# A change to a kernel

A Trainium2 kernel in raw Bass. Each change is traced through the code before it is run; then its result is given, and at the end why.

## The inputs

From the reference program:

~~~python
D_MODEL = 1024
BATCH = 1
SEQ = 1024
DEPTH = 1
HEAD_DIM = 64
H_GROUP = D_MODEL // 128
W_GROUP = H_GROUP * HEAD_DIM
N_GROUPS = 3
D_MIX = N_GROUPS * W_GROUP
D_IN = N_GROUPS * 4 * W_GROUP + H_GROUP
CHUNK = 64
N_LEFT_CHUNKS = 8
BAND = (N_LEFT_CHUNKS + 1) * CHUNK
REL_CLIP = 128
Q_BLOCK = 128
EPS = 1e-6
kernel_name = "hymba_style_sb_chunk_fox_hybrid"
_drawn_inputs = setup_inputs
def setup_inputs(seed: int = 0) -> dict:
    key = jax.random.key(seed)
    ks = jax.random.split(key, 10)
    f32 = jnp.float32
    x = jax.random.normal(ks[0], (BATCH, SEQ, D_MODEL), f32)
    norm_g = 1.0 + 0.02 * jax.random.normal(ks[1], (DEPTH, D_MODEL), f32)
    w_in = jax.random.normal(ks[2], (DEPTH, D_MODEL, D_IN), f32) * D_MODEL ** -0.5
    b_forget = 3.0 + 0.5 * jax.random.normal(ks[3], (DEPTH, H_GROUP), f32)
    q_norm_ch = 1.0 + 0.02 * jax.random.normal(ks[4], (DEPTH, HEAD_DIM), f32)
    k_norm_ch = 1.0 + 0.02 * jax.random.normal(ks[5], (DEPTH, HEAD_DIM), f32)
    q_norm_fox = 1.0 + 0.02 * jax.random.normal(ks[6], (DEPTH, HEAD_DIM), f32)
    k_norm_fox = 1.0 + 0.02 * jax.random.normal(ks[7], (DEPTH, HEAD_DIM), f32)
    rel_bias = 0.5 * jax.random.normal(ks[8], (DEPTH, H_GROUP, 2 * REL_CLIP + 1), f32)
    w_out = jax.random.normal(ks[9], (DEPTH, D_MIX, D_MODEL), f32) * D_MIX ** -0.5
    return {"x": x, "norm_g": norm_g, "w_in": w_in, "b_forget": b_forget,
            "q_norm_ch": q_norm_ch, "k_norm_ch": k_norm_ch,
            "q_norm_fox": q_norm_fox, "k_norm_fox": k_norm_fox,
            "rel_bias": rel_bias, "w_out": w_out}
def setup_inputs(seed=0):
    import zlib
    import numpy as np
    out = dict(_drawn_inputs(seed))
    spreads = {}
    factors = {'norm_g': 6.671,
     'q_norm_ch': 8.0,
     'k_norm_ch': 8.0,
     'q_norm_fox': 8.0,
     'k_norm_fox': 8.0,
     'rel_bias': 3.834}
    for name, (base, spread) in spreads.items():
        noise = np.random.default_rng([zlib.crc32(name.encode()), seed]).standard_normal(out[name].shape)
        drawn = base * np.exp(spread * noise) if base else spread * noise
        out[name] = __import__('jax').numpy.asarray(drawn.astype(out[name].dtype))
    for name, factor in factors.items():
        out[name] = (out[name] * factor).astype(out[name].dtype)
    return out
~~~

## The kernel

This version passes the check below. Parts that the changes do not touch are left out, as marked.

~~~python
from contextlib import ExitStack
import numpy as np
import concourse.bass as bass
from concourse import mybir
F32 = mybir.dt.float32
F32R = mybir.dt.float32r
ALU = mybir.AluOpType
ACT = mybir.ActivationFunctionType
AX = mybir.AxisListType
P = 128
SEQ = 1024
DM = 1024
HD = 64
HG = 8
WG = HG * HD
NGROUP = 3
DMIX = NGROUP * WG
RELW = 257
CHUNK = 64
WIN = 5
EPS = 1e-6
BIG_NEG = -1e30
KT = DM // P
TT = SEQ // P
MT = DMIX // P
PAIRS = NGROUP * HG // 2
PPG = HG // 2
NB = PAIRS * 2 * TT
HALF = 512
RING = 3
REVW = P * WIN + P
# ... lines 32 to 38 left out
def score_parts(n):
    k0, nb = window(n)
# ... lines 41 to 44 left out
    return off, [(off, k0 * P, HALF - off), (HALF, k0 * P + HALF - off, w + off - HALF)]
def chunks(n):
    nb = window(n)[1]
    return [(c, min(4, nb - c)) for c in range(0, nb, 4)]
CHUNK0 = [0]
# ... lines 50 to 61 stand in the diff
        if n < NB and j + 1 < PAIRS:
            at, end = UNIT0[r], UNIT0[r + 1]
            while at < end:
                t, k = divmod(at, KT)
                k1 = min(KT, k + end - at)
# ... lines 67 to 76 left out
        if n >= 3:
            steps.append(("fold", n - 3))
        if 1 <= n < NB + 1:
            steps.append(("turn", n - 1))
        for p in parts[1:]:
# ... lines 82 to 98 stand in the diff
    for t in range(TT):
        if t + 1 < TT:
            steps.append(("mixed", t + 1))
        steps.append(("out", t))
    return steps
# ... lines 104 to 106 left out
PLAN = plan()
# ... lines 108 to 118 left out
    return 0
TURN0, HI0 = {}, {}
_t = _h = 0
for _s in PLAN:
# ... lines 123 to 130 stand in the diff
    return PAIRS * KT + 2 * step[2]
def build(nc, x, norm_g, w_in, b_forget, q_norm_ch, k_norm_ch, q_norm_fox, k_norm_fox, rel_bias, w_out, out):
    decay_d = nc.dram_tensor("decay_scratch", (HG, SEQ), F32).ap()
    rev_d = nc.dram_tensor("bias_scratch", (HG, REVW), F32).ap()
    skew_d = nc.dram_tensor("skew_scratch", (HG, P, REVW), F32).ap()
    mix_d = nc.dram_tensor("mixed_scratch", (SEQ, DMIX), F32).ap()
    with ExitStack() as ctx:
        def sb(name, shape, dt=F32):
            return ctx.enter_context(nc.sbuf_tensor(name, shape, dt))
        def sem(name):
            return ctx.enter_context(nc.semaphore(name))
        big = sb("big", [P, 2 * MT * DM], F32R)
        hT = [big[:, i * KT * SEQ:(i + 1) * KT * SEQ].rearrange("p (k s) -> p k s", k=KT) for i in range(2)]
# ... lines 144 to 147 left out
        wraw = sb("wraw", [P, 3, HALF])
        raw = sb("raw", [P, TT, HALF])
        stack = sb("stack", [P, 2, 3, SEQ], F32R)
        vst = sb("vst", [P, 2, TT, P], F32R)
        qks = sb("qks", [P, 2, TT, 2, HD])
        gate = sb("gate", [P, 2, TT, HD])
        zbuf = sb("zbuf", [P, 2, SEQ])
        rbuf = sb("rbuf", [P, 2, SEQ + 1])
        bias = sb("bias", [P, 2, SEQ])
        pt = sb("pt", [P, RING, 4, 2, P], F32R)
        mo = sb("mo", [P, 2, TT, HD])
        ident = sb("ident", [P, P])
        identr = sb("identr", [P, P], F32R)
        foldm = sb("foldm", [P, HD])
# ... lines 162 to 168 stand in the diff
        ms = sb("ms", [P, 32])
        rs = sb("rs", [P, 32])
        mhalf = sb("mhalf", [P, 32])
        bf = sb("bf", [HG, 1])
        psS = ctx.enter_context(nc.psum_tensor("psS", [P, 2, 2 * HALF], F32))
        psT = ctx.enter_context(nc.psum_tensor("psT", [P, 2, HALF], F32))
        psO = ctx.enter_context(nc.psum_tensor("psO", [P, HALF], F32))
        psP = ctx.enter_context(nc.psum_tensor("psP", [P, HALF], F32))
        mixin = raw[:, :, :].rearrange("p a b -> p (a b)")
        mixT = [[stack[:, i, :, :].rearrange("p a b -> p (a b)")[:, q * DMIX:(q + 1) * DMIX] for q in range(2)]
# ... lines 179 to 185 stand in the diff
        s_xn = sem("s_xn")
        s_wld = [sem(f"s_wld{i}") for i in range(3)]
        s_whi = sem("s_whi")
        s_wlo = sem("s_wlo")
        s_turn = sem("s_turn")
        s_hi = sem("s_hi")
        s_evac = sem("s_evac")
        s_proj = sem("s_proj")
        s_wk = sem("s_wk")
        s_raw = sem("s_raw")
# ... lines 196 to 206 stand in the diff
        s_rem = sem("s_rem")
        s_w = sem("s_w")
        s_z = sem("s_z")
        s_nm = sem("s_nm")
# ... lines 211 to 216 left out
        s_bias = [sem("s_bias0"), sem("s_bias1")]
        s_corner = sem("s_corner")
        s_f = sem("s_f")
        s_fd = sem("s_fd")
        s_fa = sem("s_fa")
        s_sp = sem("s_sp")
        s_wf = sem("s_wf")
        s_scr = sem("s_scr")
        s_skew = sem("s_skew")
        s_rev = sem("s_rev")
        s_revd = sem("s_revd")
        s_out = [sem("s_out0"), sem("s_out1")]
        s_mx = [sem("s_mx0"), sem("s_mx1")]
# ... lines 230 to 240 stand in the diff
            return raw[:, 4 * u:4 * u + 4, (4 * s + f) * HD:(4 * s + f + 1) * HD]
        def nslot(n):
            a = 2 * TT * PPG
            return min(n, a), max(0, n - a)
        def last_turn(step):
            return TURN0[step] + turns_of(step)
        def bias_loads(n):
            return n // (2 * TT) - PPG + 1
# ... lines 249 to 264 stand in the diff
                    sp.wait_ge(s_mo[t // 2 + 1], 16 * PAIRS)
                if t >= 2:
                    sp.wait_ge(s_turn, last_turn(("mixed", t - 2)))
                sp.dma_start(mixin[:, (t % 2) * DMIX:(t % 2 + 1) * DMIX],
                             mix_d[t * P:(t + 1) * P, :]).then_inc(s_mx[t % 2], 16)
                if t < 2:
                    sp.wait_ge(s_turn, last_turn(("turn", NB - 2 + t)))
                else:
                    sp.wait_ge(s_res, t - 1)
                sp.dma_start(zbuf[:, t % 2, :], x[0, t * P:(t + 1) * P, :]).then_inc(s_xr[t % 2], 16)
            def load_weights(c):
                if c < PAIRS * KT:
                    j, k = divmod(c, KT)
                    g, jj = divmod(j, PPG)
                    src = w_in[0, k * P:(k + 1) * P, g * 4 * WG:(g + 1) * 4 * WG].rearrange(
                        "p (f c) -> p f c", f=4)[:, :, jj * P:(jj + 1) * P]
                    dst = wraw[:, c % 3, :].rearrange("p (f c) -> p f c", f=4)
                elif c < PAIRS * KT + 2 * MT:
                    k, i = divmod(c - PAIRS * KT, 2)
                    src = w_out[0, k * P:(k + 1) * P, i * HALF:(i + 1) * HALF]
# ... lines 285 to 305 stand in the diff
                        sp.dma_start(skew_d[h], rev_d[h:h + 1, :].broadcast_to([P, REVW])).then_inc(s_skew, 16)
                    sp.wait_ge(s_fd, 4)
                    sp.dma_start(decay_d, f_rows[0]).then_inc(s_scr, 16)
                if step[0] in ("weights", "wout"):
                    for i in range(1 if step[0] == "weights" else 2):
                        load_weights(wchunk(step) + i + 3)
                if step[0] == "heads" and step[1] >= PPG and step[3] == 0:
                    _, j, s, _ = step
                    if j == PPG and s == 0:
                        sp.wait_ge(s_skew, 16 * HG)
# ... lines 316 to 319 left out
                    if j // PPG == 1:
                        src = bass.AP(skew_d[head].tensor, head * P * REVW + P - 1, [[REVW - 1, P], [1, P * WIN]])
# ... lines 322 to 340 left out
            for o in s_out:
                sp.wait_ge(o, 16 * (TT // 2))
        @block.gpsimd
        def _(pool):
            nc.gpsimd.memset(ident[:, :], 0.0).then_inc(s_const, 1)
            nc.gpsimd.memset(foldm[:, :], 0.0).then_inc(s_const, 1)
            nc.gpsimd.memset(bias[:, 0, 0:386], 0.0).then_inc(s_const, 1)
            nc.gpsimd.memset(mhalf[:, :], -0.5).then_inc(s_const, 1)
            nc.gpsimd.memset(rbuf[:, :, SEQ:SEQ + 1], 1.0).then_inc(s_const, 1)
# ... lines 350 to 364 stand in the diff
                                            ALU.pow).then_inc(s_rs, 1)
                if step[0] == "stats":
                    _, j, u = step
# ... lines 368 to 413 stand in the diff
                    act.wait_ge(s_fd, 3)
                    nc.scalar.activation(f_rows[2], f_rows[1], ACT.Abs).then_inc(s_fa, 1)
                    act.wait_ge(s_fa, 2)
                    nc.scalar.activation(f_rows[2], f_rows[2], ACT.Exp, scale=-1.0).then_inc(s_fa, 1)
                    act.wait_ge(s_fa, 3)
                    nc.scalar.activation(f_rows[3], f_rows[2], ACT.Ln, bias=1.0).then_inc(s_fa, 1)
                if kind in ("weights", "wout"):
                    for i in range(1 if kind == "weights" else 2):
                        c = wchunk(step) + i
                        if kind == "weights":
                            dst = by_head(wpair[0][:, step[2], :])
                            src = wraw[:, c % 3, :].rearrange("p (f h c) -> p f h c", f=4, h=2)
                            if step[1]:
                                act.wait_ge(s_wk, KT * (step[1] - 1) + step[2] + 1)
                        else:
                            dst = wo[0][:, step[2], i * HALF:(i + 1) * HALF]
                            src = wraw[:, c % 3, :]
                            if step[2] == 0:
                                act.wait_ge(s_wk, KT * PAIRS)
                        act.wait_ge(s_wld[c % 3], 16 * (c // 3 + 1))
                        nc.scalar.activation(dst, src, ACT.Copy).then_inc(s_whi, 1)
                if kind == "raw":
                    _, j, t = step
                    i = j * TT + t
                    if t < TT - 1:
                        act.wait_ge(s_proj, j * (TT - 1) + t + 1)
# ... lines 440 to 459 stand in the diff
                if kind == "heads":
                    _, j, s, u = step
                    g = j // PPG
                    m = TURN0[step]
                    cols = slice(u * HALF, (u + 1) * HALF)
# ... lines 465 to 470 stand in the diff
                    nc.scalar.activation(stack[0:HD, s, 1, cols], psT[HD:P, m % 2, :], ACT.Copy,
# ... lines 472 to 488 stand in the diff
                    w = window(n)[1] * P
                    src = psS[:, n % 2, off:off + w]
                    q = n % 4
                    if group(n) == 0:
                        if n >= 2:
                            act.wait_ge(s_turn, last_turn(("turn", n - 2)))
                        act.wait_ge(s_scores, n + 1)
                        nc.scalar.activation(zbuf[:, n % 2, 0:w], src, ACT.Sigmoid)
                        nc.scalar.activation(rbuf[:, n % 2, 0:w], src, ACT.Sigmoid, scale=-1.0).then_inc(s_sig, 1)
                    else:
                        act.wait_ge(s_nm, nslot(n)[1] + 1)
                        if n >= 4 + 2 * TT * PPG:
                            act.wait_ge(s_rd, nslot(n)[1] - 3)
                        nc.scalar.activation(zbuf[:, n % 2, 0:w], zbuf[:, n % 2, 0:w], ACT.Exp,
                                             bias=small[:, q, 1:2], accum_out=small[:, q, 2:3]).then_inc(s_exp, 1)
# ... lines 504 to 518 left out
                if kind == "mixed":
# ... lines 520 to 524 left out
                    for u in range(MT // 4):
                        m = TURN0[step] + u
                        act.wait_ge(s_turn, m + 1)
                        nc.scalar.activation(mixT[t % 2][0][:, u * HALF:(u + 1) * HALF], psT[:, m % 2, :],
                                             ACT.Copy).then_inc(s_hi, 1)
        @block.vector
        def _(dve):
            nc.vector.memset(gain[0:HD, 0:1], HD ** -0.5)
            nc.vector.memset(gain[HD:P, 0:1], 1.0).then_inc(s_revd, 1)
            dve.wait_ge(s_gain, 6 * 16)
# ... lines 535 to 563 stand in the diff
                    dve.wait_ge(s_f, 1)
                    nc.vector.tensor_scalar(f_rows[1], psS[0:HG, 0, :], bf[:, 0:1], -1.0, ALU.add,
                                            ALU.mult).then_inc(s_fd, 1)
                    dve.wait_ge(s_fa, 4)
                    nc.vector.scalar_tensor_tensor(out=f_rows[2], in0=f_rows[1], scalar=0.0, in1=f_rows[3],
                                                   op0=ALU.max, op1=ALU.add).then_inc(s_sp, 1)
                    dve.wait_ge(s_sp, 1)
                    nc.vector.tensor_tensor_scan(out=f_rows[0], data0=f_rows[2], data1=f_rows[2], initial=0.0,
                                                 op0=ALU.add, op1=ALU.bypass).then_inc(s_fd, 1)
                if kind in ("weights", "wout"):
                    for i in range(1 if kind == "weights" else 2):
                        c = wchunk(step) + i
                        if kind == "weights":
                            hi, lo = (by_head(w[:, step[2], :]) for w in wpair)
                            src = wraw[:, c % 3, :].rearrange("p (f h c) -> p f h c", f=4, h=2)
                        else:
                            hi, lo = (w[:, step[2], i * HALF:(i + 1) * HALF] for w in wo)
                            src = wraw[:, c % 3, :]
                        dve.wait_ge(s_whi, c + 1)
                        nc.vector.tensor_tensor(lo, src, hi.bitcast(F32), ALU.subtract).then_inc(s_wlo, 1)
                if kind == "stats":
                    _, j, u = step
                    i = 2 * (j - PPG) + u
                    half = ms[:, 16 * u:16 * u + 16]
                    dve.wait_ge(s_sq, i + 1)
                    for s in range(2):
                        ins = nc.vector.tensor_reduce(half[:, 8 * s:8 * s + 8], qks[:, s, 4 * u:4 * u + 4, :, :].rearrange(
                            "p t f c -> p (t f) c"), AX.X, ALU.add)
# ... lines 592 to 610 stand in the diff
                        in1=stack[0:HD, s, 0, cols].bitcast(F32), op0=ALU.mult, op1=ALU.subtract)
                    nc.vector.scalar_tensor_tensor(
                        out=stack[HD:P, s, 1, cols], in0=psT[HD:P, m % 2, :], scalar=gain[HD:P, g:g + 1],
                        in1=stack[HD:P, s, 2, cols].bitcast(F32), op0=ALU.mult, op1=ALU.subtract)
                    nc.vector.scalar_tensor_tensor(
# ... lines 616 to 630 stand in the diff
                    w = window(n)[1] * P
                    q = n % 4
                    if group(n) == 0:
                        dve.wait_ge(s_sig, n + 1)
                        rem = rbuf[:, n % 2, 0:w]
                        nc.vector.memset(rbuf[:, n % 2, w:w + 1], 1.0).then_inc(s_rem, 1)
                        back = rem[:, ::-1]
                        nc.vector.tensor_tensor_scan(out=back, data0=back, data1=back, initial=1.0,
                                                     op0=ALU.mult, op1=ALU.bypass).then_inc(s_rem, 1)
# ... lines 640 to 665 left out
                if kind == "turn":
                    n = step[1]
                    for u, (c, nb) in enumerate(chunks(n)):
# ... lines 669 to 671 left out
                        nc.vector.tensor_tensor(pt[:, ci % RING, 0:nb, 1, :],
                                                psT[:, m % 2, 0:nb * P].rearrange("p (b q) -> p b q", b=nb),
                                                pt[:, ci % RING, 0:nb, 0, :].bitcast(F32),
                                                ALU.subtract).then_inc(s_evac, 1)
                if kind == "fold":
                    n = step[1]
                    b = n % TT
                    s = slot(n)
                    m = TURN0[step]
# ... lines 681 to 687 stand in the diff
                        nc.vector.reciprocal(small[:, n % 4, 3:4], small[:, n % 4, 2:3]).then_inc(s_rd, 1)
                        dve.wait_ge(s_rd, i + 1)
                    dve.wait_ge(s_turn, m + 1)
                    src = psT[:, m % 2, 0:HD]
                    if group(n):
                        nc.vector.scalar_tensor_tensor(out=mo[:, s, b, :], in0=src, scalar=small[:, n % 4, 3:4],
                                                       in1=gate[:, s, b, :], op0=ALU.mult,
                                                       op1=ALU.mult).then_inc(s_evac, 1)
# ... lines 696 to 716 left out
        def _(pe):
            pe.wait_ge(s_const, 11)
            for step in PLAN:
                kind = step[0]
                if kind == "x":
                    t = step[1]
                    pe.wait_ge(s_xn, t + 1)
                    for u in range(2):
                        m = TURN0[step] + u
                        if m >= 2:
# ... lines 727 to 733 stand in the diff
                    pe.wait_ge(s_evac, 2 * TT)
                    for u in range(2):
                        for i, (a, b) in enumerate(((0, 0), (0, 1), (1, 0))):
                            for k in range(KT):
                                ins = nc.tensor.matmul(psS[0:HG, 0, u * HALF:(u + 1) * HALF], wf_hl[a][:, k, :],
                                                       hT[b][:, k, u * HALF:(u + 1) * HALF],
                                                       start=(i == 0 and k == 0), stop=(i == 2 and k == KT - 1))
                    ins.then_inc(s_f, 1)
                if kind == "project":
                    _, j, t, k0, k1 = step
                    i = j * TT + t
                    if i and k0 == 0:
                        pe.wait_ge(s_raw, i)
                    for k in range(k0, k1):
                        if t == 0:
                            pe.wait_ge(s_wlo, KT * j + k + 1)
                        for q, (a, b) in enumerate(((0, 0), (0, 1), (1, 0))):
                            ins = nc.tensor.matmul(psP[:, :], hT[a][:, k, t * P:(t + 1) * P], wpair[b][:, k, :],
                                                   start=(k == 0 and q == 0), stop=(k == KT - 1 and q == 2))
                        if t == TT - 1:
                            ins.then_inc(s_wk, 1)
                    if k1 == KT and t < TT - 1:
                        ins.then_inc(s_proj, 1)
                if kind == "heads":
# ... lines 758 to 774 stand in the diff
                    s, b = slot(n), n % TT
                    if b % 4 == 0:
                        pe.wait_ge(s_evac, last_turn(("heads", n // (2 * TT), s, b // 4)))
                    if n >= 2:
                        a, bc = nslot(n - 1)
                        if group(n - 2):
                            pe.wait_ge(s_z, bc)
                        else:
                            pe.wait_ge(s_sig, a)
                    qs = stack[:, s, 0, b * P:(b + 1) * P]
                    off, parts = score_parts(n)
                    for pi, (col, key, w) in enumerate(parts):
                        dst = psS[:, n % 2, col:col + w]
                        last = pi == len(parts) - 1
                        masked = group(n) != 1 and last
                        nc.tensor.matmul(dst, qs, stack[:, s, 1, key:key + w], start=True, stop=False)
                        ins = nc.tensor.matmul(dst, qs, stack[:, s, 2, key:key + w], start=False, stop=not masked)
                        if masked:
                            end = off + P * (b + 1) if b else 256
                            m0 = (1 if b else 1 + P) - (group(n) == 2)
                            ins = nc.tensor.matmul(psS[:, n % 2, end - 256:end], identr[:, :], mask[:, m0:m0 + 256],
                                                   start=False, stop=True)
                    ins.then_inc(s_scores, 1)
                if kind == "values":
                    n = step[1]
# ... lines 800 to 806 stand in the diff
                        ci = CHUNK0[n] + u
                        pe.wait_ge(s_evac, TURN0[("turn", n)] + u + 1)
                        for i in range(nb):
                            ins = nc.tensor.matmul(psO[:, 0:2 * P], vst[:, s, k0 + c + i, :],
                                                   pt[:, ci % RING, i, :, :], start=(c + i == 0),
                                                   stop=(c + i == total - 1))
                        ins.then_inc(s_pv, 1)
                if kind == "turn":
# ... lines 815 to 820 left out
                    for u, (c, nb) in enumerate(chunks(n)):
                        m = TURN0[step] + u
                        pe.wait_ge(s_evac, m - 1)
                        for i in range(nb):
                            ins = nc.tensor.transpose(psT[:, m % 2, i * P:(i + 1) * P],
# ... lines 826 to 861 left out
def kernel(**inputs):
# ... lines 863 to 868 left out
    for name in _INS:
        a = _np.ascontiguousarray(inputs[name])
        arrays[f"in_{name}_dram"] = a
        args.append(nc.dram_tensor(f"in_{name}_dram", a.shape, _mybir.dt.from_np(a.dtype), kind="ExternalInput").ap())
    args.append(nc.dram_tensor("out_0_dram", (1, SEQ, DM), _mybir.dt.float32, kind="ExternalOutput").ap())
# ... lines 874 to 876 left out
~~~

## The check

Each version is built for the chip and then run in the instruction-level simulator with its race detector on. The run must end, and the outputs must be finite and agree with the reference within bounds. A version can fail by a data race, a semaphore race, a deadlock, NaN or inf, wrong values, a read of memory that it has not written, or a refusal by the build. The simulator fills memory that was never written with NaN and refuses most reads of bytes that still belong to an earlier tile. The race detector takes semaphore waits and drains, with what follows from them, as order. Queue order serves between TensorE's matmuls and transposes, except in the row-tile case below; on another engine it does not order a compute instruction's write after an earlier compute instruction's read, whatever the distance. It also counts as data races, when nothing orders them, two engines on one PSUM bank and 32-partition quadrant, reads included; two matmuls from different row tiles of one tiling mode into one bank and quadrant; and two Pool instructions in which different Q7 cores both read or both write the same 16 partitions, the cores being counted from each operand's start partition. A wait on an engine's compute instruction covers its earlier compute instructions. Most reads of SBUF or PSUM bytes last written under another tensor's name are refused, padding included.

## Change 1, to the kernel above

~~~diff
--- before.py
+++ after.py
@@ -50,12 +50,20 @@
 for _n in range(NB):
     CHUNK0.append(CHUNK0[-1] + len(chunks(_n)))
 def plan():
-    steps = [("x", t) for t in range(TT)] + [("forget", 0)]
-    steps += [("weights", 0, k) for k in range(KT)]
+    steps = [("square", 0), ("square", 1)]
     for t in range(TT):
+        steps.append(("x", t))
+        if t + 2 < TT:
+            steps.append(("square", t + 2))
+        if t < 4:
+            steps += [("weights", 0, 2 * t), ("weights", 0, 2 * t + 1)]
+        if t >= 4:
+            steps += [("project", 0, t - 4, 0, KT), ("raw", 0, t - 4)]
+    for t in range(4, TT):
         steps += [("project", 0, t, 0, KT), ("raw", 0, t)]
-    steps += [("weights", 1, k) for k in range(KT)]
-    steps += [("heads", 0, 0, 0)]
+    steps += [("norm", 0, 0), ("norm", 0, 1), ("heads", 0, 0, 0), ("vgate", 0, 0, 0)]
+    steps += [("weights", 1, k) for k in range(KT - 2)]
+    steps.append(("forget", 0))
     for n in range(NB + 3):
         j, r = divmod(n, 2 * TT)
         parts = []
@@ -82,17 +90,28 @@
             steps += p
         if n >= NB:
             continue
+        if r == 0:
+            if j:
+                steps.append(("norm", j, 1))
+            if j + 1 < PAIRS:
+                steps += [("weights", j + 1, KT - 2), ("weights", j + 1, KT - 1)]
         if r == 1:
-            steps += [("heads", j, 0, 1), ("heads", j, 1, 0)]
+            steps += [("heads", j, 0, 1), ("vgate", j, 0, 1), ("vgate", j, 1, 0)]
         if r == 3:
+            steps.append(("heads", j, 1, 0))
+        if r == 4:
+            steps.append(("vgate", j, 1, 1))
+        if r == 5:
             steps.append(("heads", j, 1, 1))
         if j + 1 < PAIRS:
             if r in (9, 15) and j + 1 >= PPG:
                 steps.append(("stats", j + 1, r // 15))
+            if r == 10:
+                steps.append(("norm", j + 1, 0))
             if r == 11:
-                steps.append(("heads", j + 1, 0, 0))
-        if r in (14, 15) and j + 2 < PAIRS:
-            steps += [("weights", j + 2, k) for k in range(4 * (r - 14), 4 * (r - 13))]
+                steps += [("heads", j + 1, 0, 0), ("vgate", j + 1, 0, 0)]
+        if 13 <= r and j + 2 < PAIRS:
+            steps += [("weights", j + 2, k) for k in (2 * (r - 13), 2 * (r - 13) + 1)]
         if r < MT and j + 1 == PAIRS:
             steps += [("wout", 0, r)]
     steps.append(("mixed", 0))
@@ -123,8 +142,9 @@
     TURN0[_s], HI0[_s] = _t, _h
     _t += turns_of(_s)
     _h += turns_of(_s) if _s[0] != "fold" else 0
-HEADS = {s: i for i, s in enumerate(s for s in PLAN if s[0] == "heads")}
-HEADS_A = sum(s[1] < PPG for s in HEADS)
+VGATE = {s[1:]: i for i, s in enumerate(s for s in PLAN if s[0] == "vgate")}
+NORM = {s[1:]: i for i, s in enumerate(s for s in PLAN if s[0] == "norm")}
+NORM_A = 2 * PPG
 def wchunk(step):
     if step[0] == "weights":
         return step[1] * KT + step[2]
@@ -162,7 +182,6 @@
         mask = sb("mask", [P, 386], F32R)
         ocopy = sb("ocopy", [P, P])
         osum = sb("osum", [P, 2, P])
-        gx = sb("gx", [P, KT])
         gain = sb("gain", [P, NGROUP])
         small = sb("small", [P, 4, 4])
         xs = sb("xs", [P, 2, 2])
@@ -179,7 +198,7 @@
                 for i in range(2)]
         s_const = sem("s_const")
         s_gain = sem("s_gain")
-        s_x = [sem("s_x0"), sem("s_x1")]
+        s_x = [sem(f"s_x{i}") for i in range(4)]
         s_xsq = sem("s_xsq")
         s_ms = sem("s_ms")
         s_rs = sem("s_rs")
@@ -196,11 +215,11 @@
         s_sq = sem("s_sq")
         s_sum = sem("s_sum")
         s_ss = sem("s_ss")
+        s_qc = sem("s_qc")
         s_qn = sem("s_qn")
         s_vhi = sem("s_vhi")
         s_vlo = sem("s_vlo")
         s_ge = sem("s_ge")
-        s_gr = sem("s_gr")
         s_gate = sem("s_gate")
         s_scores = sem("s_scores")
         s_sig = sem("s_sig")
@@ -230,11 +249,13 @@
         s_oacc = sem("s_oacc")
         s_res = sem("s_res")
         s_xr = [sem("s_xr0"), sem("s_xr1")]
-        wf_raw = mo[:, 0, 0, :].rearrange("p (k c) -> p k c", k=KT)
+        wf_raw = ocopy[:, 0:KT * HG].rearrange("p (k c) -> p k c", k=KT)
         wf_hl = [pt[:, 0, i, 0, 0:KT * HG].rearrange("p (k c) -> p k c", k=KT) for i in range(2)]
         f_rows = [bias[0:HG, 0, :], bias[0:HG, 1, :], rbuf[0:HG, 0, 0:SEQ], rbuf[0:HG, 1, 0:SEQ]]
-        rel_row = wraw[0:HG, 0, 0:RELW]
-        rev_row = raw[0:HG, 0:2, :].rearrange("p a b -> p (a b)")[:, 0:REVW]
+        rel_row = osum[0:HG, :, :].rearrange("p a b -> p (a b)")
+        rev_row = mo[0:HG, :, :, :].rearrange("p a b c -> p (a b c)")[:, 0:REVW]
+        gx = bias[:, 1, :]
+        xt = [raw[:, 2 * i:2 * i + 2, :].rearrange("p a b -> p (a b)") for i in range(4)]
         def by_head(w):
             return w.rearrange("p (h f c) -> p f h c", h=2, f=4)
         def part(f, s, u):
@@ -249,16 +270,6 @@
         block = ctx.enter_context(nc.Block())
         @block.sync
         def _(sp):
-            with nc.allow_non_contiguous_dma(reason="a few thousand single elements, once"):
-                sp.dma_start(gx[:, :], norm_g[0].rearrange("(k p) -> p k", p=P)).then_inc(s_gain, 16)
-                for t in range(2):
-                    sp.dma_start(zbuf[:, t, :], x[0, t * P:(t + 1) * P, :]).then_inc(s_x[t], 16)
-                for t, (q, k) in enumerate(((q_norm_ch, k_norm_ch), (q_norm_fox, k_norm_fox))):
-                    sp.dma_start(gain[0:HD, t + 1:t + 2], q.rearrange("a d -> d a")).then_inc(s_gain, 16)
-                    sp.dma_start(gain[HD:P, t + 1:t + 2], k.rearrange("a d -> d a")).then_inc(s_gain, 16)
-                sp.dma_start(bf[:, :], b_forget.rearrange("a h -> h a")).then_inc(s_gain, 16)
-            sp.dma_start(wf_raw, w_in[0, :, NGROUP * 4 * WG:].rearrange("(k p) c -> p k c", p=P)).then_inc(s_wf, 16)
-            sp.dma_start(rel_row, rel_bias[0]).then_inc(s_rev, 16)
             def load_mixed(t):
                 if t % 4 == 0:
                     sp.wait_ge(s_mo[t // 2], 16 * PAIRS)
@@ -285,21 +296,30 @@
                     dst = wraw[:, c % 3, :]
                 else:
                     return
-                if c == 0:
-                    sp.wait_ge(s_revd, 2)
                 if c >= 3:
                     sp.wait_ge(s_wlo, c - 2)
                 sp.dma_start(dst, src).then_inc(s_wld[c % 3], 16)
+            sp.dma_start(xt[0], x[0, 0:P, :]).then_inc(s_x[0], 16)
+            sp.dma_start(gx, norm_g[0:1, :].broadcast_to([P, DM])).then_inc(s_gain, 16)
+            for t in range(1, 4):
+                sp.dma_start(xt[t], x[0, t * P:(t + 1) * P, :]).then_inc(s_x[t], 16)
+            for c in range(3):
+                load_weights(c)
+            with nc.allow_non_contiguous_dma(reason="the gains, once"):
+                for t, (q, k) in enumerate(((q_norm_ch, k_norm_ch), (q_norm_fox, k_norm_fox))):
+                    sp.dma_start(gain[0:HD, t + 1:t + 2], q.rearrange("a d -> d a")).then_inc(s_gain, 16)
+                    sp.dma_start(gain[HD:P, t + 1:t + 2], k.rearrange("a d -> d a")).then_inc(s_gain, 16)
+                sp.dma_start(bf[:, :], b_forget.rearrange("a h -> h a")).then_inc(s_gain, 16)
+            sp.dma_start(wf_raw, w_in[0, :, NGROUP * 4 * WG:].rearrange("(k p) c -> p k c", p=P)).then_inc(s_wf, 16)
+            sp.dma_start(rel_row, rel_bias[0, :, 1:RELW]).then_inc(s_rev, 16)
             for step in PLAN:
-                if step[0] == "x" and step[1] + 2 < TT:
-                    t = step[1] + 2
-                    sp.wait_ge(s_turn, 2 * (t - 1))
-                    sp.dma_start(zbuf[:, t % 2, :], x[0, t * P:(t + 1) * P, :]).then_inc(s_x[t % 2], 16)
-                if step[0] == "x" and step[1] == TT - 1:
+                if step[0] == "x" and step[1] + 4 < TT:
+                    t = step[1] + 4
+                    sp.wait_ge(s_turn, 2 * (t - 3))
+                    sp.dma_start(xt[t % 4], x[0, t * P:(t + 1) * P, :]).then_inc(s_x[t % 4], 16)
+                if step == ("x", 4):
                     sp.wait_ge(s_revd, 2)
                     sp.dma_start(rev_d, rev_row).then_inc(s_scr, 16)
-                    for c in range(3):
-                        load_weights(c)
                 if step[0] == "forget":
                     sp.wait_ge(s_scr, 16)
                     for h in range(HG):
@@ -350,15 +370,15 @@
             pool.wait_ge(s_const, 5)
             nc.gpsimd.affine_select(out=ident[:, :], in_=ident[:, :], compare_op=ALU.not_equal, fill=1.0,
                                     base=0, pattern=[[-1, P]], channel_multiplier=1).then_inc(s_const, 1)
-            nc.gpsimd.affine_select(out=foldm[:, :], in_=foldm[:, :], compare_op=ALU.not_equal, fill=1.0,
+            nc.gpsimd.affine_select(out=foldm[:, :], in_=foldm[:, :], compare_op=ALU.not_equal, fill=0.5,
                                     base=0, pattern=[[-1, HD]], channel_multiplier=1).then_inc(s_const, 1)
             nc.gpsimd.affine_select(out=bias[:, 0, 0:386], in_=bias[:, 0, 0:386], compare_op=ALU.is_gt, fill=BIG_NEG,
                                     base=129, pattern=[[-1, 386]], channel_multiplier=1).then_inc(s_const, 1)
             pool.wait_ge(s_const, 8)
-            nc.gpsimd.affine_select(out=foldm[:, :], in_=foldm[:, :], compare_op=ALU.not_equal, fill=1.0,
+            nc.gpsimd.affine_select(out=foldm[:, :], in_=foldm[:, :], compare_op=ALU.not_equal, fill=0.5,
                                     base=-HD, pattern=[[-1, HD]], channel_multiplier=1).then_inc(s_const, 1)
             for step in PLAN:
-                if step[0] == "x":
+                if step[0] == "square":
                     t = step[1]
                     pool.wait_ge(s_ms, t + 1)
                     nc.gpsimd.tensor_tensor(xs[:, t % 2, 1:2], xs[:, t % 2, 0:1], mhalf[:, 0:1],
@@ -368,46 +388,47 @@
                     pool.wait_ge(s_ss, 2 * (j - PPG) + u + 1)
                     nc.gpsimd.tensor_tensor(rs[:, 16 * u:16 * u + 16], ms[:, 16 * u:16 * u + 16], mhalf[:, 0:16],
                                             ALU.pow).then_inc(s_rs, 1)
-                if step[0] == "heads":
+                if step[0] == "norm" and step[1] < PPG:
+                    _, j, u = step
+                    pool.wait_ge(s_raw, TT * j + 4 * u + 4)
+                    if j:
+                        pool.wait_ge(s_turn, last_turn(("heads", j - 1, 1, u)))
+                    nc.gpsimd.tensor_copy(
+                        qks[:, :, 4 * u:4 * u + 4, :, :].rearrange("p s t f c -> p t s (f c)"),
+                        raw[:, 4 * u:4 * u + 4, :].rearrange("p t (s c) -> p t s c", s=2)[:, :, :, 0:P]).then_inc(s_qc, 1)
+                    pool.wait_ge(s_qc, NORM[j, u] + 1)
+                if step[0] == "vgate" and step[1] // PPG == 1 and step[3] == 0:
                     _, j, s, u = step
-                    i = HEADS[step]
-                    pool.wait_ge(s_ge, i + 1)
-                    if j >= PPG:
-                        pool.wait_ge(s_gr, 2 * (i - HEADS_A) + 2)
-                    nc.gpsimd.tensor_tensor(gate[:, s, 4 * u:4 * u + 4, :], gate[:, s, 4 * u:4 * u + 4, :],
-                                            part(3, s, u), ALU.mult).then_inc(s_gate, 1)
-                    if j // PPG == 1 and u == 0:
-                        jj = j - PPG
-                        pool.wait_ge(s_bias[s], 16 * (jj + 1))
-                        pool.wait_ge(s_gate, i + 1)
-                        nc.gpsimd.memset(bias[0:CHUNK, s, P * WIN - CHUNK:P * WIN], BIG_NEG).then_inc(s_corner, 1)
-                        pool.wait_ge(s_corner, 2 * (2 * jj + s) + 1)
-                        nc.gpsimd.memset(bias[CHUNK:P, s, 0:CHUNK], BIG_NEG).then_inc(s_corner, 1)
-                        pool.wait_ge(s_corner, 2 * (2 * jj + s) + 2)
+                    jj = j - PPG
+                    pool.wait_ge(s_bias[s], 16 * (jj + 1))
+                    nc.gpsimd.memset(bias[0:CHUNK, s, P * WIN - CHUNK:P * WIN], BIG_NEG).then_inc(s_corner, 1)
+                    pool.wait_ge(s_corner, 2 * (2 * jj + s) + 1)
+                    nc.gpsimd.memset(bias[CHUNK:P, s, 0:CHUNK], BIG_NEG).then_inc(s_corner, 1)
+                    pool.wait_ge(s_corner, 2 * (2 * jj + s) + 2)
         @block.scalar
         def _(act):
             act.wait_ge(s_const, 9)
             nc.scalar.activation(identr[:, :], ident[:, :], ACT.Copy).then_inc(s_const, 1)
             nc.scalar.activation(mask[:, :], bias[:, 0, 0:386], ACT.Copy).then_inc(s_const, 1)
-            act.wait_ge(s_gain, 6 * 16)
-            act.wait_ge(s_fd, 1)
             for step in PLAN:
                 kind = step[0]
+                if kind == "square":
+                    t = step[1]
+                    act.wait_ge(s_x[t % 4], 16 * (t // 4 + 1))
+                    if t:
+                        act.wait_ge(s_xsq, t)
+                    if t >= 2:
+                        act.wait_ge(s_xn, t - 1)
+                    nc.scalar.activation(rbuf[:, 0, 0:SEQ], xt[t % 4], ACT.Square,
+                                         accum_out=xs[:, t % 2, 0:1]).then_inc(s_xsq, 1)
                 if kind == "x":
                     t = step[1]
-                    act.wait_ge(s_x[t % 2], 16 * (t // 2 + 1))
-                    if t:
-                        act.wait_ge(s_xn, t)
-                    nc.scalar.activation(rbuf[:, 0, 0:SEQ], zbuf[:, t % 2, :], ACT.Square,
-                                         accum_out=xs[:, t % 2, 0:1]).then_inc(s_xsq, 1)
                     for u in range(2):
                         m = TURN0[step] + u
                         act.wait_ge(s_turn, m + 1)
-                        for i in range(4):
-                            k = 4 * u + i
-                            ins = nc.scalar.activation(hT[0][:, k, t * P:(t + 1) * P], psT[:, m % 2, i * P:(i + 1) * P],
-                                                       ACT.Copy, scale=gx[:, k:k + 1])
-                        ins.then_inc(s_hi, 1)
+                        nc.scalar.activation(hT[0][:, 4 * u:4 * u + 4, t * P:(t + 1) * P],
+                                             psT[:, m % 2, :].rearrange("p (k q) -> p k q", k=4),
+                                             ACT.Copy).then_inc(s_hi, 1)
                 if kind == "forget":
                     act.wait_ge(s_wf, 16)
                     nc.scalar.activation(wf_hl[0], wf_raw, ACT.Copy).then_inc(s_fa, 1)
@@ -440,20 +461,19 @@
                     else:
                         act.wait_ge(s_wk, KT * (j + 1))
                     if t % 4 == 0 and j:
-                        used = HEADS[("heads", j - 1, 1, t // 4)]
-                        act.wait_ge(s_vlo, used + 1)
-                        act.wait_ge(s_gate, used + 1)
+                        act.wait_ge(s_vlo, VGATE[j - 1, 1, t // 4] + 1)
+                        act.wait_ge(s_gate, VGATE[j - 1, 1, t // 4] + 1)
+                        norms = NORM[j - 1, t // 4] + 1
                         if j <= PPG:
-                            act.wait_ge(s_turn, last_turn(("heads", j - 1, 1, t // 4)))
+                            act.wait_ge(s_qc, norms)
                         else:
-                            act.wait_ge(s_qn, used - HEADS_A + 1)
-                    if i == 0:
-                        act.wait_ge(s_scr, 16)
+                            act.wait_ge(s_qn, norms - NORM_A)
+                    if j == 0:
+                        act.wait_ge(s_turn, 2 * (t // 2 + 5))
                     nc.scalar.activation(raw[:, t, :], psP[:, :], ACT.Copy).then_inc(s_raw, 1)
                 if kind == "stats":
                     _, j, u = step
-                    if j > PPG:
-                        act.wait_ge(s_turn, last_turn(("heads", j - 1, 1, u)))
+                    act.wait_ge(s_turn, last_turn(("heads", j - 1, 1, u)))
                     nc.scalar.activation(qks[:, :, 4 * u:4 * u + 4, :, :].rearrange("p s t f c -> p t s (f c)"),
                                          raw[:, 4 * u:4 * u + 4, :].rearrange("p t (s c) -> p t s c", s=2)[:, :, :, 0:P],
                                          ACT.Square).then_inc(s_sq, 1)
@@ -465,6 +485,8 @@
                     last = (j - 1) * 2 * TT + (s + 1) * TT
                     if j:
                         act.wait_ge(s_scores, last)
+                    else:
+                        act.wait_ge(s_fd, 1)
                     act.wait_ge(s_turn, m + 1)
                     nc.scalar.activation(stack[0:HD, s, 0, cols], psT[0:HD, m % 2, :], ACT.Copy,
                                          scale=gain[0:HD, g:g + 1])
@@ -472,17 +494,16 @@
                                          scale=gain[HD:P, g:g + 1])
                     nc.scalar.activation(stack[HD:P, s, 2, cols], psT[HD:P, m % 2, :], ACT.Copy,
                                          scale=gain[HD:P, g:g + 1]).then_inc(s_hi, 1)
+                if kind == "vgate":
+                    _, j, s, u = step
+                    last = (j - 1) * 2 * TT + (s + 1) * TT
                     if j:
                         act.wait_ge(s_pv, CHUNK0[last])
                     nc.scalar.activation(vst[:, s, 4 * u:4 * u + 4, 0:HD], part(2, s, u), ACT.Copy).then_inc(s_vhi, 1)
                     if j:
                         act.wait_ge(s_evac, last_turn(("fold", last - TT + 4 * u + 3)))
-                    if g == 0:
-                        nc.scalar.activation(gate[:, s, 4 * u:4 * u + 4, :], part(3, s, u),
-                                             ACT.Sigmoid).then_inc(s_ge, 1)
-                    else:
-                        nc.scalar.activation(gate[:, s, 4 * u:4 * u + 4, :], part(3, s, u), ACT.Exp,
-                                             scale=-1.0).then_inc(s_ge, 1)
+                    nc.scalar.activation(gate[:, s, 4 * u:4 * u + 4, :], part(3, s, u), ACT.Tanh,
+                                         scale=0.5).then_inc(s_ge, 1)
                 if kind == "scores":
                     n = step[1]
                     off, _ = score_parts(n)
@@ -535,29 +556,27 @@
             dve.wait_ge(s_revd, 1)
             nc.vector.tensor_scalar(gain[0:HD, 1:3], gain[0:HD, 1:3], HD ** -0.5, None, ALU.mult).then_inc(s_fd, 1)
             dve.wait_ge(s_rev, 16)
-            nc.vector.tensor_copy(rev_row[:, 0:HALF], rel_row[:, RELW - 1:RELW].broadcast_to([HG, HALF]))
-            nc.vector.tensor_copy(rev_row[:, HALF:HALF + RELW - 2], rel_row[:, RELW - 2:0:-1])
+            nc.vector.tensor_copy(rev_row[:, 0:HALF], rel_row[:, RELW - 2:RELW - 1].broadcast_to([HG, HALF]))
+            nc.vector.tensor_copy(rev_row[:, HALF:HALF + RELW - 2], rel_row[:, 0:RELW - 2][:, ::-1])
             nc.vector.memset(rev_row[:, HALF + RELW - 2:REVW], 0.0).then_inc(s_revd, 1)
             for step in PLAN:
                 kind = step[0]
-                if kind == "x":
+                if kind == "square":
                     t = step[1]
                     dve.wait_ge(s_xsq, t + 1)
                     nc.vector.tensor_scalar(xs[:, t % 2, 0:1], xs[:, t % 2, 0:1], 1.0 / DM, EPS, ALU.mult,
                                             ALU.add).then_inc(s_ms, 1)
                     dve.wait_ge(s_rs, t + 1)
-                    nc.vector.tensor_scalar(zbuf[:, t % 2, :], zbuf[:, t % 2, :], xs[:, t % 2, 1:2], None,
-                                            ALU.mult).then_inc(s_xn, 1)
+                    nc.vector.scalar_tensor_tensor(out=xt[t % 4], in0=xt[t % 4], scalar=xs[:, t % 2, 1:2], in1=gx,
+                                                   op0=ALU.mult, op1=ALU.mult).then_inc(s_xn, 1)
+                if kind == "x":
+                    t = step[1]
                     for u in range(2):
                         m = TURN0[step] + u
                         dve.wait_ge(s_hi, HI0[step] + u + 1)
-                        for i in range(4):
-                            k = 4 * u + i
-                            ins = nc.vector.scalar_tensor_tensor(
-                                out=hT[1][:, k, t * P:(t + 1) * P], in0=psT[:, m % 2, i * P:(i + 1) * P],
-                                scalar=gx[:, k:k + 1], in1=hT[0][:, k, t * P:(t + 1) * P].bitcast(F32),
-                                op0=ALU.mult, op1=ALU.subtract)
-                        ins.then_inc(s_evac, 1)
+                        ks, q = slice(4 * u, 4 * u + 4), slice(t * P, (t + 1) * P)
+                        nc.vector.tensor_tensor(hT[1][:, ks, q], psT[:, m % 2, :].rearrange("p (k q) -> p k q", k=4),
+                                                hT[0][:, ks, q].bitcast(F32), ALU.subtract).then_inc(s_evac, 1)
                 if kind == "forget":
                     dve.wait_ge(s_fa, 1)
                     nc.vector.tensor_tensor(wf_hl[1], wf_raw, wf_hl[0].bitcast(F32), ALU.subtract).then_inc(s_fd, 1)
@@ -592,19 +611,20 @@
                     ins.then_inc(s_sum, 1)
                     dve.wait_ge(s_sum, i + 1)
                     nc.vector.tensor_scalar(half, half, 1.0 / HD, EPS, ALU.mult, ALU.add).then_inc(s_ss, 1)
-                if kind == "heads":
-                    _, j, s, u = step
-                    g = j // PPG
-                    i = HEADS[step]
-                    m = TURN0[step]
-                    cols = slice(u * HALF, (u + 1) * HALF)
-                    if g:
-                        dve.wait_ge(s_rs, TT + 2 * (j - PPG) + u + 1)
+                if kind == "norm" and step[1] >= PPG:
+                    _, j, u = step
+                    dve.wait_ge(s_rs, TT + NORM[j, u] - NORM_A + 1)
+                    for s in range(2):
                         r = rs[:, 16 * u + 8 * s:16 * u + 8 * s + 8].rearrange("p (t f) -> p t f", f=2)
                         for f in range(2):
                             ins = nc.vector.tensor_tensor(qks[:, s, 4 * u:4 * u + 4, f, :], part(f, s, u),
                                                           r[:, :, f:f + 1].broadcast_to([P, TT // 2, HD]), ALU.mult)
-                        ins.then_inc(s_qn, 1)
+                    ins.then_inc(s_qn, 1)
+                if kind == "heads":
+                    _, j, s, u = step
+                    g = j // PPG
+                    m = TURN0[step]
+                    cols = slice(u * HALF, (u + 1) * HALF)
                     dve.wait_ge(s_hi, HI0[step] + 1)
                     nc.vector.scalar_tensor_tensor(
                         out=stack[HD:P, s, 0, cols], in0=psT[0:HD, m % 2, :], scalar=gain[0:HD, g:g + 1],
@@ -616,15 +636,16 @@
                         out=stack[0:HD, s, 2, cols], in0=psT[HD:P, m % 2, :], scalar=gain[HD:P, g:g + 1],
                         in1=stack[HD:P, s, 2, cols].bitcast(F32), op0=ALU.mult, op1=ALU.subtract
                     ).then_inc(s_evac, 1)
+                if kind == "vgate":
+                    _, j, s, u = step
+                    i = VGATE[j, s, u]
                     dve.wait_ge(s_vhi, i + 1)
                     nc.vector.tensor_tensor(vst[:, s, 4 * u:4 * u + 4, HD:P], part(2, s, u),
                                             vst[:, s, 4 * u:4 * u + 4, 0:HD].bitcast(F32), ALU.subtract).then_inc(s_vlo, 1)
-                    if g:
-                        gh = gate[:, s, 4 * u:4 * u + 4, :]
-                        dve.wait_ge(s_ge, i + 1)
-                        nc.vector.tensor_scalar(gh, gh, 3.0e38, 1.0, ALU.min, ALU.add).then_inc(s_gr, 1)
-                        dve.wait_ge(s_gr, 2 * (i - HEADS_A) + 1)
-                        nc.vector.reciprocal(gh, gh).then_inc(s_gr, 1)
+                    gh = gate[:, s, 4 * u:4 * u + 4, :]
+                    dve.wait_ge(s_ge, i + 1)
+                    nc.vector.scalar_tensor_tensor(out=gh, in0=gh, scalar=1.0, in1=part(3, s, u), op0=ALU.add,
+                                                   op1=ALU.mult).then_inc(s_gate, 1)
                 if kind == "scores":
                     n = step[1]
                     off, _ = score_parts(n)
@@ -681,7 +702,7 @@
                     if b % 4 == 0:
                         if n >= 2 * TT:
                             dve.wait_ge(s_mo[2 * (b // 4) + s], 16 * (n // (2 * TT)))
-                        dve.wait_ge(s_gate, HEADS[("heads", n // (2 * TT), s, b // 4)] + 1)
+                        dve.wait_ge(s_gate, VGATE[n // (2 * TT), s, b // 4] + 1)
                     if group(n):
                         i = nslot(n)[1]
                         dve.wait_ge(s_exp, i + 1)
@@ -727,7 +748,7 @@
                             pe.wait_ge(s_evac, m - 1)
                         for i in range(4):
                             ins = nc.tensor.transpose(psT[:, m % 2, i * P:(i + 1) * P],
-                                                      zbuf[:, t % 2, (4 * u + i) * P:(4 * u + i + 1) * P], ident[:, :])
+                                                      xt[t % 4][:, (4 * u + i) * P:(4 * u + i + 1) * P], ident[:, :])
                         ins.then_inc(s_turn, 1)
                 if kind == "forget":
                     pe.wait_ge(s_fd, 2)
@@ -758,17 +779,14 @@
                     _, j, s, u = step
                     m = TURN0[step]
                     if j < PPG:
-                        pe.wait_ge(s_raw, TT * j + 4 * u + 4)
+                        pe.wait_ge(s_qc, NORM[j, u] + 1)
                     else:
-                        pe.wait_ge(s_qn, HEADS[step] - HEADS_A + 1)
+                        pe.wait_ge(s_qn, NORM[j, u] - NORM_A + 1)
                     pe.wait_ge(s_evac, m - 1)
                     for i in range(4):
                         t = 4 * u + i
-                        if j < PPG:
-                            src = raw[:, t, 2 * s * P:2 * s * P + P]
-                        else:
-                            src = qks[:, s, t, :, :].rearrange("p f c -> p (f c)")
-                        ins = nc.tensor.transpose(psT[:, m % 2, i * P:(i + 1) * P], src, ident[:, :])
+                        ins = nc.tensor.transpose(psT[:, m % 2, i * P:(i + 1) * P],
+                                                  qks[:, s, t, :, :].rearrange("p f c -> p (f c)"), ident[:, :])
                     ins.then_inc(s_turn, 1)
                 if kind == "scores":
                     n = step[1]
@@ -800,7 +818,7 @@
                     s = slot(n)
                     k0, total = window(n)
                     if n % 4 == 0:
-                        pe.wait_ge(s_vlo, HEADS[("heads", n // (2 * TT), s, n % TT // 4)] + 1)
+                        pe.wait_ge(s_vlo, VGATE[n // (2 * TT), s, n % TT // 4] + 1)
                     if n:
                         pe.wait_ge(s_os, n)
                     for u, (c, nb) in enumerate(chunks(n)):
~~~

### Trace

1. The hunks, in diff order.
- Plan: "square" steps are added, weights 0 and projections 0..3 are interleaved with x, "forget" moves behind projection 0 and the first heads, and "norm" and "vgate" are split out of "heads".
- Tables: HEADS becomes VGATE and NORM. Buffer gx [P,KT] is dropped.
- Semaphores: s_x becomes four, s_qc is added, s_gr is dropped.
- Aliases: wf_raw goes to ocopy, rel_row to osum, rev_row to mo, gx to bias[:,1,:], and xt[0..3] to raw pairs.
- SP: loads are reordered, x prefetches four deep, and the rev_d store sits at ("x",4).
- Pool: foldm is filled with 0.5, pow is in "square", qks is copied in "norm", and the corner memsets are in "vgate".
- ACT: Square is split out, x evacuation is one instruction, raw has new waits, heads(0) waits s_fd, and the gate uses Tanh.
- DVE: the norm gain is applied to xt, x evacuates by subtract, and norm, vgate and fold get new indices.
- PE: x transposes read xt, heads transposes read qks, and values waits use VGATE.

2. x ring. Tile t sits in xt[t%4]. SP at ("x",t') loads t'+4 after `sp.wait_ge(s_turn, 2 * (t - 3))`. For t'=0 this is 2, both transposes of tile 0. For t'=3 it is 8, tile 3. ACT waits `s_x[t % 4], 16 * (t // 4 + 1)`: 16 for tiles 0..3, 32 for 4..7. Each semaphore has one load in flight, because its second load follows a transpose that depends on the first. The counts agree.

3. Statistics. Square t overwrites rbuf after s_xsq>=t, and overwrites xs[:,t%2,0:1] after s_xn>=t-1, which is DVE's completion of square t-2. Pool's read of that slot precedes s_rs, which DVE waited for. DVE's gx read needs the broadcast load; `dve.wait_ge(s_gain, 6 * 16)` counts one gx, four gains and one bf, so all six have landed.

4. Does raw overwrite live x tiles? raw[:,t] lies in xt[t//2], whose last tile is 4+t//2. Its transposes end at s_turn 2*(t//2+5). The wait is 10 for t=0,1, 12 for t=2,3 and 16 for t=6,7. PE performs x 4 before project 0 and x 5 before project 1, so no cycle arises. The line `act.wait_ge(s_turn, 2 * (t // 2 + 5))` is exact.

5. Removed order: "forget" held `pe.wait_ge(s_evac, 2 * TT)` ahead of every projection. It now comes after them. What orders projection reads of hT[1], which DVE writes? PE's x step waits `s_evac, m - 1` for m>=2.
- x 4 has m=8,9, so PE has seen s_evac>=8: tiles 0..3. Project(0,0) is covered.
- x 7 has m=14,15, so PE has seen s_evac>=14: tiles 0..6. Projects 3..6 are covered.
- Project(0,7) reads `hT[a][:, k, 896:1024]` with a=1. Those columns are written by DVE's x 7 evacuations, which bring s_evac to 15 and 16. PE has only 14.

6. Could another wait supply 15 and 16? Project(0,7) waits s_raw>=7 and s_wlo only for t==0.
- s_raw 7 comes from ACT's raw 6. ACT waited for s_proj 7 and s_turn 16, both PE increments. ACT's own hT[0] writes of x 7 precede raw 6, so hT[0] is covered, but DVE's are not.
- s_wlo 8 comes from DVE's weights(0,7), placed after x 3 and before x 7.
- s_xn is from squares, the last of which stands before x 6's projection.
- The next s_evac wait is heads(0,0,0), m=16, value 15, behind the projection on PE.
So no chain orders DVE's two x 7 writes before project(0,7)'s reads. Three projections stand between in time, but PE time is no semaphore. The Trainium skill ("Trainium Architecture — The Big Picture") says engines run in parallel and are ordered only through semaphores. This is an unordered write and read of SBUF.

7. Setup aliases. rev_row now covers mo[0:8], flat 0:768. SP reads it into rev_d at ("x",4) with s_scr +16. The old `act.wait_ge(s_scr, 16)` at raw 0 is gone; the printed waiter is SP at "forget". fold(0) has DVE write mo[:,0,0,:]. Its printed waits are s_gate 1, s_turn and, for n>=16, s_mo. SP's loads after "forget" begin at chunk 17, consumed from r=13. For fold(0) the printed lines show no wait on `s_scr` by DVE; a few fold and load lines are left out, so this one is a secondary suspicion.

8. wf_raw in ocopy is read by ACT and DVE at "forget"; PE's forget waits s_fd 2 and s_f follows. bias[:,1] becomes f_rows[1] after s_f, and PE had waited s_evac 16, which follows DVE's last gx read. ACT's heads(0) read gain after s_fd 1, set by DVE after the gain loads.

9. norm. Pool's copy waits for s_raw 8j+4u+4 and, for j>0, for the previous head's transposes. PE waits s_qc NORM+1. Norm indices run (0,0),(0,1),(1,0)..., so s_qc and s_rs offsets match plan order. Raw reuse waits for s_qc or s_qn of the same half. Pool input and output both start at partition 0, in SBUF.

10. Gate. (tanh(g/2)+1)*g is twice g*sigmoid(g), and foldm's 0.5 halves the folded sum; values agree. vgate reads vst and gate old users through s_pv and s_evac waits. rel_row holds rel_bias 1..256: index RELW-2=255 is the old 256, and the reversed 0:255 gives old 255..1. Both are in bounds.

11. Weighing. Step 6 holds on every schedule: no semaphore path exists whatever the timing. Step 7 points the same way but less surely. Values, space and counts otherwise look sound, and no cycle was found. The forecast is a data race, first between DVE's x 7 evacuation into hT[1] and PE's project(0,7).

Verdict before the run: it fails with a data race (chance of passing: 4 in 100).

### Result

The version failed with a data race.

~~~text
RaceCondition: Single-core race (core 0)
READ(big) without proper synchronization with prior op WRITE(big) which is DVE instruction #45, but this READ is only synchronized with DVE instructions through #44.
Prior Instruction I-3789 : DVE TensorTensor wait:S[s_hi]>=15 out=[dt.float32r@big_set+9088:[[24576, 128], [1024, 4], [1, 128]]] in=[dt.float32@psT_set:[[1024, 128], [1, 512]], dt.float32@big_set+896:[[24576, 128], [1024, 4], [1, 128]]] op=AluOpType.subtract  update:S[s_evac]++1
Current Instruction I-8040 :  PE Matmult out=[dt.float32@psP_set:[[512, 128], [1, 512]]] in=[dt.float32r@big_set+16384:[[24576, 128], [1, 512]], dt.float32r@big_set+9088:[[24576, 128], [1, 128]]] start_tensor_calc=False stop_tensor_calc=False tile_size=(128, 128) tile_position=(0, 0)  update:S[s_wk]++1
~~~

## Trying a fix

Step 5: DVE #45, after s_hi>=15, writes big_set+9088, hT[1] of tile 7; project(0,7) knows only #44. Each first-pair projection must wait its tile's s_evac. Moving "forget" equally exposed psS and rbuf to scores(0); step 7's mo read lacks s_scr.

~~~diff
--- before.py
+++ after.py
@@ -579,4 +579,5 @@
                                                 hT[0][:, ks, q].bitcast(F32), ALU.subtract).then_inc(s_evac, 1)
                 if kind == "forget":
+                    dve.wait_ge(s_scr, 16)
                     dve.wait_ge(s_fa, 1)
                     nc.vector.tensor_tensor(wf_hl[1], wf_raw, wf_hl[0].bitcast(F32), ALU.subtract).then_inc(s_fd, 1)
@@ -764,4 +765,6 @@
                     _, j, t, k0, k1 = step
                     i = j * TT + t
+                    if j == 0 and k0 == 0:
+                        pe.wait_ge(s_evac, 2 * t + 2)
                     if i and k0 == 0:
                         pe.wait_ge(s_raw, i)
@@ -800,4 +803,6 @@
                         else:
                             pe.wait_ge(s_sig, a)
+                    if n == 0:
+                        pe.wait_ge(s_fd, 4)
                     qs = stack[:, s, 0, b * P:(b + 1) * P]
                     off, parts = score_parts(n)
~~~

For tile 7 the wait is 16, both evacuations. At scores(0), s_fd 4 follows DVE's psS read and its scan of rbuf, and s_scores carries this to ACT. DVE's s_scr 16 puts fold(0) after the rev_row store; the decay increment needs s_fd 4, later still. Every awaited step stands earlier in the plan or inside "forget", so no cycle appears. Left-out lines and other moved aliases remain the main risk. Chance of passing: 82 in 100.

The patched version passed the check.

The run confirms that the reported pair is ordered; the patched version was not run on a chip. The patch cures the fault. "Each first-pair projection must wait" is false: projections 0, 1 and 2 are covered by the waits in x 4, x 5 and x 6 (8, 10 and 12), and projections 3 to 6 by x 7's 14. Only projection 7 lacked its wait. No run tested the other two hunks alone. "step 7's mo read lacks s_scr" rests partly on left-out lines. At `scores(0)` `psS` needs only 3. The 4 is for `rbuf`, which ACT's sigmoids write after `s_scores`.

## Why change 1 failed

The deciding rule is the checker's: only waits, drains and what follows from them order two engines. The Trainium skill's "Trainium Architecture — The Big Picture" agrees and calls unsynced access a real hazard. Before the change, `pe.wait_ge(s_evac, 2 * TT)` protected every projection. On a chip, four projections run on PE between x 7 and this read, so stale data is possible but looks unlikely (not run).

The trace in hindsight. The forecast was right; steps 5 and 6 decided it, with the exact pair. Step 6 is false in "Three projections stand between": `project` 3, 4, 5 and 6 make four. Step 5's "It now comes after them" holds only for the projections of pair 0; those of later pairs still follow "forget".

The trace missed further pairs that the printed lines leave unordered and that the patched version orders, two of them these. `scores(0)` writes `psS` slot 0 while DVE's "forget" `tensor_scalar` may still read it (`s_fd` 3). ACT's first sigmoids write `rbuf` while DVE may still read `f_rows[2]` and `f_rows[3]` (`s_fd` 4). No message shows either.

Step 7's doubt about `mo` rested partly on left-out lines. The patched version adds an `s_scr` wait for it; no message reported that pair.

To carry over. When a step holding a wait such as `pe.wait_ge(s_evac, 2 * TT)` moves later, recount for each consumer that now runs before it which value of that semaphore the engine has seen, the last trip above all, and check the moved step's own buffers against the work that now follows it closely.
